# A change to a kernel

A Trainium2 kernel in Tile for eight cores. Each change is traced through the code before it is run; then its result is given, and at the end why.

## The inputs

From the reference program:

~~~python
D_MODEL = 1024
BATCH = 1
SEQ = 512
DEPTH = 2
N_A_LAYERS = DEPTH // 2
N_B_LAYERS = DEPTH - N_A_LAYERS
EPS = 1e-5
N_MOD = 9
D_FF = 2816
FFN_HALF = 0.5
SSM_EXPAND = 2
D_INNER = SSM_EXPAND * D_MODEL
SSM_HEADDIM = 64
SSM_HEADS = D_INNER // SSM_HEADDIM
SSM_GROUPS = 8
SSM_STATE = 128
CONV_WIDTH = 4
CHUNK = 128
CONV_DIM = D_INNER + 2 * SSM_GROUPS * SSM_STATE
IN_PROJ_DIM = D_INNER + CONV_DIM + SSM_HEADS
ATT_HEADS = 16
KV_HEADS = 4
HEAD_DIM = 64
WINDOW = 128
kernel_name = "yoco_mamba2_swa_sink_macaron_adaln"
~~~

The reference program's inputs, by name, type and shape, before any split over the cores:

~~~text
x: bfloat16 [1, 512, 1024]
c: bfloat16 [1, 1024]
ffn_norm_w: bfloat16 [2, 2, 1024]
ffn_w_gu: bfloat16 [2, 2, 1024, 5632]
ffn_w_down: bfloat16 [2, 2, 2816, 1024]
mod_w: bfloat16 [2, 1024, 9216]
mod_b: bfloat16 [2, 9216]
mix_norm_w: bfloat16 [2, 1024]
ssm_w_in: bfloat16 [1, 1024, 6176]
ssm_conv_w: bfloat16 [1, 4, 4096]
ssm_conv_b: bfloat16 [1, 4096]
ssm_dt_bias: bfloat16 [1, 32]
ssm_a_log: bfloat16 [1, 32]
ssm_d: bfloat16 [1, 32]
ssm_norm_w: bfloat16 [1, 2048]
ssm_w_out: bfloat16 [1, 2048, 1024]
kv_norm_w: bfloat16 [1024]
kv_mod_w: bfloat16 [1024, 2048]
kv_mod_b: bfloat16 [2048]
w_kv: bfloat16 [1024, 512]
b_kv: bfloat16 [512]
attn_w_q: bfloat16 [1, 1024, 1024]
attn_b_q: bfloat16 [1, 1024]
attn_sinks: bfloat16 [1, 16]
attn_w_o: bfloat16 [1, 1024, 1024]
attn_b_o: bfloat16 [1, 1024]
final_norm_w: bfloat16 [1024]
~~~

## The kernel

This version passes the check below.

~~~python
import einops
import numpy as np
from concourse import mybir
import concourse.bass as bass
from concourse.masks import make_identity
AF = mybir.ActivationFunctionType
OP = mybir.AluOpType
AX = mybir.AxisListType
BF = mybir.dt.bfloat16
HF = mybir.dt.float16
F32 = mybir.dt.float32
I32 = mybir.dt.int32
U16 = mybir.dt.uint16
ALL = ("core_a", "core_b", "hbm")
P = 128
EPS = 1e-5
DEPTH = 3
SEMS = 64
PW = 1000.0
XABUFS = 4
XA = 0.3
XB = 0.6
LN1, LN2 = 0.9406, -0.2518
YS = 1.0 / 256
NQ = 4
T = 128
def input_shard_spec():
    return {
        "c": (None, ALL),
        "mod_w": (None, ALL, None),
        "kv_mod_w": (ALL, None),
        "ffn_w_down": (None, None, ALL, None),
        "ssm_w_out": (None, ALL, None),
        "ssm_norm_w": (None, ALL),
        "ssm_dt_bias": (None, ALL),
        "ssm_a_log": (None, ALL),
        "ssm_d": (None, ALL),
        "attn_w_q": (None, None, ALL),
        "attn_b_q": (None, ALL),
        "attn_sinks": (None, ALL),
        "attn_w_o": (None, ALL, None),
    }
def kernel(tc, ins, outs):
    from contextlib import ExitStack
    with ExitStack() as es:
        _body(tc, ins, outs, es)
class Tl:
    def __init__(self, pool, shape, dt, name, psum=False, real=None, key=None):
        self.pool, self.shape, self.dt, self.name, self.psum, self.real = pool, shape, dt, name, psum, real
        row = np.empty([1] + list(shape[1:]), np.uint8)
        self.lo = row.__array_interface__["data"][0]
        self.arr = np.broadcast_to(row, shape)
        self.row = row
        self.acc = []
        self.ops = 0
        self.first = self.pe = None
        self.fin = 0.0
    def __getitem__(self, ix):
        return Vw(self, [("__getitem__", (ix,), {})], self.arr[ix], self.dt)
class Vw:
    def __init__(self, t, chain, arr, dt):
        self.t, self.chain, self.arr, self.dt = t, chain, arr, dt
    def _n(self, what, a, kw, arr, dt=None):
        return Vw(self.t, self.chain + [(what, a, kw)], arr, dt or self.dt)
    def __getitem__(self, ix):
        return self._n("__getitem__", (ix,), {}, self.arr[ix])
    def rearrange(self, pat, **kw):
        return self._n("rearrange", (pat,), kw, einops.rearrange(self.arr, pat, **kw))
    def unsqueeze(self, d):
        return self._n("unsqueeze", (d,), {}, np.expand_dims(self.arr, d))
    def to_broadcast(self, s):
        return self._n("to_broadcast", (s,), {}, np.broadcast_to(self.arr, s))
    def bitcast(self, dt):
        return self._n("bitcast", (dt,), {}, self.arr, dt)
    def span(self):
        a = self.arr
        if self.t.psum:
            return 0, self.t.row.size
        lo = a.__array_interface__["data"][0] - self.t.lo
        if lo < 0 or lo >= self.t.row.size:
            return 0, self.t.row.size
        return lo, lo + 1 + sum((n - 1) * s for n, s in zip(a.shape, a.strides))
    def real(self):
        r = self.t.real
        for what, a, kw in self.chain:
            r = getattr(r, what)(*a, **kw)
        return r
    def free(self):
        return int(np.prod(self.arr.shape[1:]))
def rl(x):
    return x.real() if isinstance(x, Vw) else x
class Op:
    __slots__ = ("eng", "dur", "fn", "pre", "suc", "left", "ready", "prio", "ix", "new", "tiles", "end", "vis", "res", "tab", "net", "start", "switch")
class Prog:
    SET = {AF.Silu: "S", AF.Exp: "E"}
    def __init__(self):
        self.ops = []
        self.prio = 0.0
        self.hold = ()
        self.pools = {}
        for e in ("tensor", "vector", "scalar", "gpsimd", "sync"):
            setattr(self, e, Eng(self, e))
    def tile(self, pool, shape, dt, name, bufs, psum=False):
        if name not in self.pools:
            self.pools[name] = [bufs, [(0.0, i) for i in range(bufs)],
                                [pool.tile(shape, dt, name=f"{name}_{i}") for i in range(bufs)]]
        t = Tl(pool, shape, dt, name, psum)
        t.key = name
        return t
    def add(self, eng, dur, fn, reads, writes, tab=None, net=None, after=()):
        o = Op()
        o.eng, o.dur, o.fn, o.tab, o.net = eng, dur, fn, tab, net
        o.prio, o.ix = self.prio, len(self.ops)
        o.pre, o.suc, o.new, o.tiles, o.res = {}, [], [], [], None
        acc = [(v, False) for v in reads] + [(v, True) for v in writes]
        for v, w in acc:
            lo, hi = v.span()
            for l2, h2, p, pw in v.t.acc:
                if (w or pw) and l2 < hi and lo < h2 and p is not o:
                    o.pre[p.ix] = p
        for v, w in acc:
            if not any(v.t is x for x in o.tiles):
                o.tiles.append(v.t)
                v.t.ops += 1
                if v.t.pool is not None:
                    if v.t.first is None:
                        v.t.first = o
                        o.new.append(v.t)
                    else:
                        o.pre[v.t.first.ix] = v.t.first
            lo, hi = v.span()
            if w:
                v.t.acc = [x for x in v.t.acc if not (lo <= x[0] and x[1] <= hi)]
            v.t.acc.append((lo, hi, o, w))
        for p in (*after, *self.hold):
            o.pre[p.ix] = p
        if eng == "tensor":
            t = writes[0].t
            if t.pe is not None:
                o.pre[t.pe.ix] = t.pe
            t.pe = o
        self.ops.append(o)
        return o
    def run(self, tc):
        ops = self.ops
        for o in ops:
            o.left = len(o.pre)
            o.ready = 0.0
            for p in o.pre.values():
                p.suc.append(o)
        for o in reversed(ops):
            o.end = o.dur + (sum(o.net) if o.net else 0.15) + max((p.end for p in o.suc), default=0.0)
        top = max(o.end for o in ops)
        for o in ops:
            o.prio = PW * o.prio + o.ix
        free = {e: 0.0 for e in ("tensor", "vector", "scalar", "gpsimd", "sync")}
        dma = [0.0]
        tab = "S"
        self.nc.scalar.preload_act_table_set("silu_and_others")
        cand = {e: [] for e in free}
        for o in ops:
            if not o.left:
                cand[o.eng].append(o)
        order = []
        while len(order) < len(ops):
            best = None
            for e, lst in cand.items():
                pick = None
                for o in lst:
                    t = max(free[e], o.ready)
                    ok = True
                    for tl in o.new:
                        slots = self.pools[tl.key][1]
                        if not slots:
                            ok = False
                            break
                        t = max(t, min(slots)[0])
                    if not ok:
                        continue
                    if o.tab and o.tab != tab:
                        t = t + 1.28
                    k = (t, o.prio, o.ix)
                    if pick is None:
                        pick = (k, o)
                    else:
                        (t2, p2, i2), o2 = pick
                        if t <= free[e] + 1e-9 and t2 <= free[e] + 1e-9 or abs(t - t2) < 0.05:
                            if (o.prio, o.ix) < (p2, i2):
                                pick = (k, o)
                        elif t < t2:
                            pick = (k, o)
                if pick and (best is None or pick[0][0] < best[0][0]):
                    best = pick
            if best is None:
                raise RuntimeError("no op can be placed: " + str([(e, [(o.ix, [t.name for t in o.new]) for o in l][:6]) for e, l in cand.items()]))
            (t, _, _), o = best
            e = o.eng
            cand[e].remove(o)
            for tl in o.new:
                slots = self.pools[tl.key][1]
                tl.slot = min(slots)[1]
                slots.remove(min(slots))
            o.switch = o.tab if o.tab and o.tab != tab else None
            tab = o.tab or tab
            o.start = t
            end = t + o.dur
            free[e] = end
            if o.net is not None:
                lag, busy, tail = o.net
                dma[0] = max(dma[0], end + lag) + busy
                vis = dma[0] + tail
            else:
                vis = end
            o.end = vis
            order.append(o)
            for tl in o.tiles:
                tl.ops -= 1
                tl.fin = max(tl.fin, vis)
                if tl.ops == 0 and tl.pool is not None:
                    self.pools[tl.key][1].append((tl.fin + 0.1, tl.slot))
            for s in o.suc:
                if o.net is not None:
                    r = vis
                elif s.eng == e:
                    r = vis + {"vector": 0.125, "scalar": 0.15, "tensor": 0.0, "gpsimd": 0.1, "sync": 0.0}[e]
                else:
                    r = vis + (0.2 if e == "tensor" else 0.15)
                s.ready = max(s.ready, r)
                s.left -= 1
                if not s.left:
                    cand[s.eng].append(s)
        order.sort(key=lambda o: (o.start, o.ix))
        for o in order:
            for tl in o.new:
                tl.real = self.pools[tl.key][2][tl.slot]
            if o.switch:
                self.nc.scalar.preload_act_table_set({"S": "silu_and_others", "E": "exp_and_others"}[o.switch])
            o.res = o.fn()
        self.total = max(o.end for o in ops)
class Eng:
    def __init__(self, prog, e):
        self.prog, self.e = prog, e
    def __getattr__(self, m):
        def call(*a, **kw):
            prog, e = self.prog, self.e
            views = [x for x in list(a) + list(kw.values()) if isinstance(x, Vw)]
            out = [kw[k] for k in ("out", "accum_out") if k in kw]
            if "out" not in kw:
                out.insert(0, a[0])
            out = [x for x in out if isinstance(x, Vw)]
            reads = [x for x in views if not any(x is y for y in out)]
            n = max(x.free() for x in views) if e != "tensor" else views[2].free() if len(views) > 2 else 1
            o0 = out[0]
            tab = None
            if e == "tensor":
                dur = max(n * 0.00052, 0.026) * (4 if views[1].dt == F32 else 1)
            elif e == "scalar":
                ps = any(x.t.psum for x in reads)
                dur = (0.05 if ps else 0.093) + 0.00084 * n + (0.093 if "accum_out" in kw else 0.0)
                tab = Prog.SET.get(a[2])
            elif e == "vector":
                half = all(x.dt not in (F32, I32) and not x.t.psum for x in views)
                ps = any(x.t.psum for x in views)
                if m == "scalar_tensor_tensor":
                    dur = 0.065 + 0.0012 * n
                elif m in ("tensor_scalar", "tensor_copy", "memset"):
                    dur = 0.065 + (0.00104 if ps else 0.00039 if half else 0.00077) * n
                    if isinstance(kw.get("scalar1"), Vw) and isinstance(kw.get("scalar2"), Vw):
                        dur += 0.12
                else:
                    dur = 0.065 + (0.00052 if half else 0.00104) * n
            else:
                dur = 0.1 + (0.0037 if m == "tensor_scalar" else 0.0019) * n
            nc = prog.nc
            def fn():
                return getattr(getattr(nc, e), m)(*[rl(x) for x in a], **{k: rl(v) for k, v in kw.items()})
            return prog.add(e, dur, fn, reads, out, tab)
        return call
def _body(tc, ins, outs, es):
    nc = tc.nc
    ins = {k: v[:] for k, v in ins.items()}
    G8 = [list(range(8))]
    cst = es.enter_context(tc.sbuf_pool(name="cst", bufs=1))
    psum = es.enter_context(tc.psum_pool(name="psum", bufs=1))
    R = Prog()
    R.nc = nc
    def ct(shape, dt, name):
        return Tl(None, shape, dt, name, real=cst.tile(shape, dt, name=name))
    def wt(shape, dt, name, bufs=3):
        return R.tile(cst, shape, dt, name, bufs)
    def gu_bank():
        return R.tile(psum, [P, 512], F32, "bk", 6, True)
    dn_bank = ms_bank = gu_bank
    def ex_bank():
        return R.tile(psum, [P, 512], F32, "ex", 2, True)
    R.prio = -10
    pid = nc.sync.partition_id()
    pida = nc.scalar.partition_id()
    chain = []
    def dma(eng, out, in_, after=None):
        def fn():
            d = getattr(nc, eng).dma_start(out=rl(out), in_=rl(in_))
            if after is not None:
                tc.add_manual_dep(d.ins, after.res.ins.name,
                                  mybir.DependencyInfo(mybir.DependencyClass.Sync, mybir.DependencyReason.DATA),
                                  reason="bounded load backlog")
            return d
        v = out if isinstance(out, Vw) else in_
        us = v.free() * P * 2 / 330e3
        return R.add(eng, 0.39, fn, [x for x in (in_,) if isinstance(x, Vw)], [x for x in (out,) if isinstance(x, Vw)],
                     net=(0.65, us, 0.9), after=[after] if after is not None else [])
    def dmas(eng, pairs, tile):
        def fn():
            for o, i in pairs:
                r = getattr(nc, eng).dma_start(out=rl(o), in_=i)
            return r
        us = sum(o.free() * o.arr.shape[0] for o, _ in pairs) * 2 / 330e3
        R.add(eng, 0.39 * len(pairs), fn, [], [tile], net=(0.65, us, 0.9))
    def load(out, in_):
        chain.append(dma("sync", out, in_, chain[-DEPTH] if len(chain) >= DEPTH + 1 else None))
    def load2(out, in_, n, ax):
        w = out.arr.shape[ax] // n
        for i in range(n):
            ix = (slice(None),) * ax + (slice(i * w, (i + 1) * w if i < n - 1 else out.arr.shape[ax]),)
            load(out[ix], in_[ix])
    c_sb = ct([P, 1], BF, name="c_sb")
    dma("scalar", c_sb[:], ins["c"].rearrange("o p -> p o"))
    modw = [ct([P, 9 * 1024], BF, name=f"modw{l}") for l in range(2)]
    kvmw = ct([P, 2048], BF, name="kvmw")
    load2(modw[0][:, 0:2048], ins["mod_w"][0, :, 0:2048], 2, 1)
    R.add("scalar", 0.97, lambda: None, [], [])
    R.add("sync", 0.95, lambda: None, [], [])
    def sndt():
        return wt([P, 8, 8, 16], HF, name="snd")
    def row1k(t, n):
        return t[0:n].bitcast(BF).rearrange("p a b c -> p (a b c)")
    xot = sndt()
    xo = row1k(xot, P)
    xpairs = [(xo[32 * t:32 * t + 16, :], ins["x"][0, bass.ds(pida * 16 + t * T, 16), :]) for t in range(NQ)]
    dmas("scalar", xpairs, xot[:])
    rowsA = ct([104, P], BF, name="rowsA")
    rowsB = ct([P, P], BF, name="rowsB")
    rows2 = ct([32, P], BF, name="rows2")
    mbr = ins["mod_b"].rearrange("l (j c) -> l j c", c=P)
    dmas("scalar", [(rowsA[0:72, :], mbr[0]),
                    (rowsA[72:104, :], ins["ffn_norm_w"].rearrange("a b (k c) -> (a b k) c", c=P))], rowsA[:])
    gu = []
    dn = []
    def load_gu(l, i):
        if l == 0:
            both = ct([P, 8 * 704 + 3 * 1024], BF, name=f"ffw{l}{i}")
        else:
            both = modw[i]
        w = both[:, 0:8 * 704].rearrange("p (k f) -> p k f", k=8)
        v = ins["ffn_w_gu"][l, i].rearrange("(k p) f -> p k f", p=P)
        for k0, k1 in ((0, 2), (2, 5), (5, 8)):
            load(w[:, k0:k1, 0:352], v[:, k0:k1, bass.ds(pid * 352, 352)])
            load(w[:, k0:k1, 352:704], v[:, k0:k1, bass.ds(pid * 352 + 2816, 352)])
        gu.append(both)
    def load_dn(l, i):
        d = gu[2 * l + i][:, 8 * 704:8 * 704 + 3 * 1024].rearrange("p (k f) -> p k f", k=3)
        load2(d[:, 0:2, :], ins["ffn_w_down"][l, i, 0:256, :].rearrange("(k p) d -> p k d", p=P), 2, 1)
        load(d[0:96, 2, :], ins["ffn_w_down"][l, i, 256:352, :])
        dn.append(d)
    load_gu(0, 0)
    load_dn(0, 0)
    load2(modw[0][:, 2048:5120], ins["mod_w"][0, :, 2048:5120], 3, 1)
    R.prio = 0.1
    pidq = pid
    dmas("sync", [(rowsB[0:72, :], mbr[1]),
                  (rowsB[72:88, :], ins["mix_norm_w"].rearrange("a (k c) -> (a k) c", c=P)),
                  (rowsB[88:96, :], ins["kv_norm_w"].rearrange("(k c) -> k c", c=P)),
                  (rowsB[96:112, :], ins["kv_mod_b"].rearrange("(k c) -> k c", c=P)),
                  (rowsB[112:120, :], ins["final_norm_w"].rearrange("(k c) -> k c", c=P)),
                  (rowsB[120:128, :], ins["attn_b_o"].rearrange("a (k c) -> (a k) c", c=P))], rowsB[:])
    R.prio = -10
    win = ct([P, 8, 772], BF, name="win")
    wi = ins["ssm_w_in"][0].rearrange("(k p) f -> p k f", p=P)
    load2(win[:, :, 260:516], wi[:, :, bass.ds(pid * 256 + 2048, 256)], 2, 1)
    load(win[:, :, 516:644], wi[:, :, bass.ds(pid * P + 4096, P)])
    load(win[:, :, 644:772], wi[:, :, bass.ds(pid * P + 5120, P)])
    load2(win[:, :, 0:256], wi[:, :, bass.ds(pid * 256, 256)], 2, 1)
    load(win[:, :, 256:260], wi[:, :, bass.ds(pid * 4 + 6144, 4)])
    R.prio = 0.1
    cw = ins["ssm_conv_w"][0]
    dma("sync", rows2[0:4, :], cw[:, bass.ds(pidq * 256, P)])
    dma("sync", rows2[4:8, :], cw[:, bass.ds(pidq * 256 + P, P)])
    dma("sync", rows2[8:12, :], cw[:, bass.ds(pidq * P + 2048, P)])
    dma("sync", rows2[12:16, :], cw[:, bass.ds(pidq * P + 3072, P)])
    cb = ins["ssm_conv_b"]
    cbrow = ct([1, 512], BF, name="cbrow")
    dma("sync", cbrow[:, 0:256], cb[:, bass.ds(pidq * 256, 256)])
    dma("sync", cbrow[:, 256:384], cb[:, bass.ds(pidq * P + 2048, P)])
    dma("sync", cbrow[:, 384:512], cb[:, bass.ds(pidq * P + 3072, P)])
    dma("sync", rows2[16:18, :], ins["ssm_norm_w"].rearrange("o (a c) -> (o a) c", a=2))
    dma("sync", rows2[18:19, :], ins["attn_b_q"])
    kvs = pid // 2
    for j in range(2):
        dma("sync", rows2[19:20, 64 * j:64 * j + 64], ins["b_kv"].unsqueeze(0)[:, bass.ds(kvs * 64, 64)])
    hv = ct([P, 4, 4], BF, name="hv")
    dma("sync", hv[:, 0, :], ins["ssm_dt_bias"].broadcast_to([P, 4]))
    dma("sync", hv[:, 1, :], ins["ssm_a_log"].broadcast_to([P, 4]))
    dma("sync", hv[:, 2, :], ins["ssm_d"].broadcast_to([P, 4]))
    dma("sync", hv[:, 3, 0:2], ins["attn_sinks"].broadcast_to([P, 2]))
    bv = ct([P, 64], BF, name="bv")
    dma("sync", bv[:], ins["b_kv"].unsqueeze(0)[:, bass.ds(kvs * 64 + 256, 64)].broadcast_to([P, 64]))
    R.prio = -10
    wout = ct([P, 2, 1024], BF, name="wout")
    load2(wout[:], ins["ssm_w_out"][0].rearrange("(k p) d -> p k d", p=P), 2, 1)
    load2(modw[0][:, 5120:9216], ins["mod_w"][0, :, 5120:9216], 4, 1)
    load2(modw[1][:], ins["mod_w"][1], 9, 1)
    load2(kvmw[:], ins["kv_mod_w"], 2, 1)
    load_gu(0, 1)
    load_dn(0, 1)
    wkk = ct([P, 8, P], BF, name="wkk")
    wv = ct([P, 8, 64], BF, name="wv")
    wkvv = ins["w_kv"].rearrange("(k p) f -> p k f", p=P)
    for j in range(2):
        load(wkk[:, :, 64 * j:64 * j + 64], wkvv[:, :, bass.ds(kvs * 64, 64)])
    load(wv[:], wkvv[:, :, bass.ds(kvs * 64 + 256, 64)])
    wq = ct([P, 8, P], BF, name="wq")
    load(wq[:], ins["attn_w_q"][0].rearrange("(k p) f -> p k f", p=P))
    wo = ct([P, 1024], BF, name="wo")
    load(wo[:], ins["attn_w_o"][0])
    ident = ct([P, P], BF, name="ident")
    R.add("gpsimd", 0.4, lambda: make_identity(nc, ident.real[:]), [], [ident[:]])
    ones = ct([P, P], BF, name="ones")
    R.vector.memset(ones[:], 1.0)
    tri = ct([P, P], BF, name="tri")
    R.gpsimd.affine_select(out=tri[:], in_=ones[:], compare_op=OP.is_ge, fill=0.0, base=0,
                            pattern=[[1, P]], channel_multiplier=-1)
    strict = ct([P, P], BF, name="strict")
    R.gpsimd.affine_select(out=strict[:], in_=ones[:], compare_op=OP.is_gt, fill=0.0, base=0,
                            pattern=[[-1, P]], channel_multiplier=1)
    tri32 = ct([P, P], F32, name="tri32")
    R.gpsimd.tensor_copy(tri32[:], tri[:])
    ones32 = ct([P, P], F32, name="ones32")
    R.gpsimd.tensor_copy(ones32[:], ones[:])
    Gt = [ct([P, 8, T], HF, name=f"G{h}") for h in range(NQ)]
    Gk = [ct([P, 8, T], HF, name=f"Gk{h}") for h in range(NQ)]
    Rt = [ct([P, 8, T], HF, name=f"R{h}") for h in range(NQ)]
    M1 = ct([P, 8, 16], F32, name="M1")
    M2 = ct([P, 8, 3], F32, name="M2")
    M3 = ct([P, 8, 15], F32, name="M3")
    M2g = ct([P, 8, 3], F32, name="M2g")
    M3g = ct([P, 8, 15], F32, name="M3g")
    cc = es.enter_context(tc.collective(
        replica_groups=G8, sems=SEMS,
        shared_outs=[t.real[:] for t in (*Gt, *Gk, *Rt, M1, M2, M3, M2g, M3g)]))
    semi = iter(cc.sems)
    def send(dst, src, dt, **how):
        s = next(semi)
        def fn():
            d, r = rl(dst), rl(src)
            if dt is not None:
                d, r = d.bitcast(dt), r.bitcast(dt)
            inc = cc.remote_dma_broadcast_einops(d, r, remote_sem=s, **how)
            cc.wait_inc(s, inc, acquire=[rl(dst)])
        size = dst.free() * (4 if dst.dt == F32 else 2)
        R.add("gpsimd", 0.06, fn, [src], [dst], net=(0.33, 0.000356 * size, 0.33))
    def a2a(dst, src):
        send(dst, src, None, rearrange="R P S F -> S P R F")
    def ag(dst, src, dt=U16):
        send(dst, src, dt, repeat="R P F -> S P R F")
    caf = ct([P, 1], F32, name="caf")
    R.scalar.activation(caf[:], c_sb[:], AF.Silu)
    ca = ct([P, 2], BF, name="ca")
    R.vector.tensor_copy(ca[:, 0:1], caf[:])
    R.vector.tensor_sub(ca[:, 1:2], caf[:], ca[:, 0:1])
    mod = ct([P, 20, 8], F32, name="mod")
    def mod_part(items, M, bank, Mg=None):
        n = len(items)
        ps = bank()
        for i, (w, col) in enumerate(items):
            for b in range(8):
                o = i * 8 + b if Mg is None else b * n + i
                R.tensor.matmul(ps[:, 2 * o:2 * o + 2], w[:, col + b * P: col + (b + 1) * P], ca[:], start=True, stop=True)
        snd = ct([P, 8 * n], F32, name=f"snd{n}")
        R.vector.tensor_reduce(out=snd[:], in_=ps[:, 0:16 * n].rearrange("p (o e) -> p o e", e=2), axis=AX.X, op=OP.add)
        if Mg is None:
            ag(M[:], snd[:], F32)
            red = ct([P, n, 8], F32, name=f"red{n}")
            R.vector.tensor_reduce(out=red[:].rearrange("p i b -> p (i b)"), in_=M[:].rearrange("p r f -> p f r"), axis=AX.X, op=OP.add)
            return red[:]
        a2a(M[:], snd[:].rearrange("p (s i) -> p s i", s=8))
        red = ct([P, n], F32, name=f"red{n}")
        R.vector.tensor_reduce(out=red[:], in_=M[:].rearrange("p r f -> p f r"), axis=AX.X, op=OP.add)
        ag(Mg[:], red[:], F32)
        return Mg[:].rearrange("p r i -> p i r")
    def transpose_rows(rw, n, name, bank=ms_bank):
        ps = bank()
        R.tensor.matmul(ps[:, 0:n], rw[0:n, :], ident[0:n, 0:n], start=True, stop=True)
        t = ct([P, n], F32, name=name)
        R.vector.tensor_copy(t[:], ps[:, 0:n])
        return t
    def blk(t, lo, n=1):
        v = t[:, lo * 8:(lo + n) * 8]
        return v.rearrange("p (j b) -> p j b", b=8) if n > 1 else v
    red1 = mod_part([(modw[0], 0), (modw[0], 1024)], M1, ms_bank)
    xT = ct([P, NQ, 8, 16], F32, name="xT")
    ps0 = []
    for q in range(NQ):
        pst = gu_bank()
        for b in range(8):
            R.tensor.matmul(pst[:, b * 16:(b + 1) * 16], xo[32 * q:32 * q + 16, b * P:(b + 1) * P], ident[32 * q:32 * q + 16, 32 * q:32 * q + 16], start=True, stop=True)
        pv = pst[:, 0:P].rearrange("p (b t) -> p b t", b=8)
        R.vector.tensor_copy(xT[:, q], pv)
        sq = wt([P, 8, 16], BF, name="sq")
        R.scalar.activation(sq[:], pv, AF.Square)
        p0 = gu_bank()
        for b in range(8):
            R.tensor.matmul(p0[:, 0:16], ones[:], sq[:, b, :], start=(b == 0), stop=(b == 7))
        ps0.append(p0)
    vecA = transpose_rows(rowsA, 104, "vecA")
    R.vector.tensor_add(mod[:, 0:2], red1, blk(vecA, 0, 2))
    amul = ct([P, 7, 8], F32, name="amul")
    R.vector.scalar_tensor_tensor(out=amul[:, 0], in0=mod[:, 1], scalar=1.0, in1=blk(vecA, 9), op0=OP.add, op1=OP.mult)
    gates = ct([P, 6, 8], F32, name="gates")
    def rsqrt_small(out, ss, n, scale, eps):
        p = out.arr.shape[0]
        K = (16.0 / 5.0) ** 2
        def w(nm, dt=F32):
            return wt([p, n], dt, name=f"rq_{nm}{n}_{p}")
        v = w("v")
        R.vector.tensor_scalar(out=v[:], in0=ss, scalar1=K * scale, scalar2=K * eps, op0=OP.mult, op1=OP.add)
        y = w("y")
        R.vector.tensor_scalar(out=y[:].bitcast(I32), in0=v[:].bitcast(I32), scalar1=-0.5, scalar2=float(0x5F3759DF) - 2.0 ** 31, op0=OP.mult, op1=OP.add)
        r = w("r")
        if n == 1:
            R.vector.tensor_scalar(out=r[:], in0=y[:], scalar1=v[:], scalar2=y[:], op0=OP.mult, op1=OP.mult)
        else:
            b = w("b")
            R.vector.tensor_mul(b[:], y[:], v[:])
            R.vector.tensor_mul(r[:], b[:], y[:])
        t1, t2 = w("t"), w("u")
        R.vector.scalar_tensor_tensor(out=t1[:], in0=r[:], scalar=-4.2, in1=r[:], op0=OP.add, op1=OP.mult)
        R.vector.scalar_tensor_tensor(out=t2[:], in0=t1[:], scalar=7.0, in1=r[:], op0=OP.add, op1=OP.mult)
        R.vector.scalar_tensor_tensor(out=out, in0=t2[:], scalar=-7.0, in1=y[:], op0=OP.add, op1=OP.mult)
    def tb(ap):
        return ap.unsqueeze(1).to_broadcast([P, 8, 16])
    def cb_(ap):
        return ap.unsqueeze(2).to_broadcast([P, 8, 16])
    def targets(stage, q):
        return [(stage, Gt[q])] + ([(6, Gk[q])] if stage == 3 else [])
    def scaled(stage, q, eng=None):
        out = []
        for st, dst in targets(stage, q):
            t = wt([P, 8, 16], F32, name="xa", bufs=XABUFS)
            (eng or R.gpsimd).tensor_mul(t[:], xT[:, q], cb_(amul[:, st]))
            out.append(t)
        return out
    def modulated(stage, q, xa, rs):
        for (st, dst), t in zip(targets(stage, q), xa):
            R.vector.tensor_mul(t[:], t[:], tb(rs))
            pay = wt([P, 8, 16], HF, name="pay")
            R.vector.tensor_add(pay[:], t[:], cb_(mod[:, (0, 3, 6, 9, 12, 15, 18)[st]]))
            if st in (1, 6):
                send(dst[:], pay[:], U16, repeat="R P B F -> S P B (R F)")
            else:
                ag(dst[:], pay[:].rearrange("p b t -> p (b t)"))
    def send_x(stage, q):
        xs = xT[:, q]
        sq = wt([P, 8, 16], BF, name="sq")
        R.scalar.activation(sq[:], xs, AF.Square)
        ps = ex_bank()
        if stage < 6:
            for b in range(8):
                R.tensor.matmul(ps[:, 0:16], ones[:], sq[:, b, :], start=(b == 0), stop=(b == 7))
            pend["f", q] = ps, scaled(stage, q)
            return
        for b in range(8):
            R.tensor.matmul(ps[0:16, 0:1], sq[:, b, :], ones[:, 0:1], start=(b == 0), stop=(b == 7))
        uf = wt([P, 8, 16], HF, name="uf")
        R.vector.tensor_mul(uf[:], xs, cb_(blk(vec["N"], 14)))
        pf = [dn_bank(), dn_bank()]
        for b in range(8):
            R.tensor.matmul(pf[b // 4][0:16, (b % 4) * P:(b % 4 + 1) * P], uf[:, b, :], ident[:], start=True, stop=True)
        pend["f", q] = ps, pf
    def send_h(stage, q):
        ps, more = pend.pop(("f", q))
        if stage < 6:
            rs = wt([P, 16], F32, name="rs")
            rsqrt_small(rs[:], ps[:, 0:16], 16, 1.0 / 1024, EPS)
            modulated(stage, q, more, rs[:])
            return
        rs = wt([16, 1], F32, name="rsf")
        rsqrt_small(rs[:], ps[0:16, 0:1], 1, 1.0 / 1024, EPS)
        pay = row1k(sndt(), 16)
        R.scalar.activation(pay[:, 0:512], more[0][0:16, :], AF.Copy, scale=rs[:])
        R.vector.tensor_scalar(out=pay[:, 512:1024], in0=more[1][0:16, :], scalar1=rs[:], scalar2=None, op0=OP.mult)
        fin = Gt[q][:].bitcast(BF).rearrange("p r d -> p (r d)")
        send(fin, pay, U16, repeat="R P F -> S (R P) F")
        dma("sync", outs[0][0, q * T:(q + 1) * T, :], fin)
    def reduce_update(g, q, bias=None):
        Rq = Rt[q]
        xs = xT[:, q]
        t4 = wt([P, 4, T], HF, name="t4", bufs=2)
        R.vector.tensor_add(t4[:], Rq[:, 0:4, :], Rq[:, 4:8, :])
        t2 = wt([P, 2, T], HF, name="t2")
        R.vector.tensor_add(t2[:], t4[:, 0:2, :], t4[:, 2:4, :])
        ys = wt([P, 8, 16], F32, name="ys")
        R.vector.tensor_add(ys[:].rearrange("p b t -> p (b t)"), t2[:, 0, :], t2[:, 1, :])
        if bias is not None:
            R.vector.tensor_add(ys[:], ys[:], cb_(bias))
        R.vector.tensor_mul(ys[:], ys[:], cb_(gates[:, g]))
        R.vector.tensor_add(xs, ys[:], xs)
    def gb(G, k):
        return G[:, :, k * 16:(k + 1) * 16]
    def gs(G, k):
        return G[:, k, :]
    def proj(o, w, lo, m, G, gb):
        for k in range(8):
            R.tensor.matmul(o, w[:, k, lo:lo + m], gb(G, k), start=(k == 0), stop=(k == 7))
    pend = {}
    def partial_out(q, wblocks, act):
        pend[q] = (wblocks, act)
    def finish_out(q):
        wblocks, act = pend.pop(q)
        snd = sndt()
        nk = len(act)
        for pr in range(2):
            pd = dn_bank()
            for j in range(4):
                for k in range(nk):
                    R.tensor.matmul(pd[:, j * T:(j + 1) * T], wblocks(k, 4 * pr + j), act[k], start=(k == 0), stop=(k == nk - 1))
            R.scalar.activation(snd[:, :, 4 * pr:4 * pr + 4, :], pd[:].rearrange("p (b s t) -> p s b t", b=4, s=8), AF.Copy)
        a2a(Rt[q][:], snd[:].rearrange("p s b t -> p s (b t)"))
    def ffn(f, q):
        w = gu[f]
        pg, pu = gu_bank(), gu_bank()
        for ps, base in ((pg, 0), (pu, 352)):
            for t in range(3):
                for k in range(8):
                    lo = k * 704 + base + t * P
                    R.tensor.matmul(ps[:, t * T:(t + 1) * T], w[:, lo:lo + P], gb(Gt[q], k), start=(k == 0), stop=(k == 7))
        s = wt([P, 3, T], F32, name="s", bufs=2)
        R.scalar.activation(s[:], pg[:, 0:384].rearrange("p (t c) -> p t c", t=3), AF.Silu)
        act = wt([P, 3, T], HF, name="act")
        R.vector.tensor_mul(act[:], s[:], pu[:, 0:384].rearrange("p (t c) -> p t c", t=3))
        ms = [P, P, 96]
        partial_out(q, lambda k, d: dn[f][0:ms[k], k, d * P:(d + 1) * P], [act[0:ms[k], k, :] for k in range(3)])
    for q in range(NQ):
        rs = wt([P, 16], F32, name="rs")
        rsqrt_small(rs[:], ps0[q][:, 0:16], 16, 1.0 / 1024, EPS)
        modulated(0, q, scaled(0, q, R.vector if q == 0 else R.gpsimd), rs[:])
    mb = {}
    vec = {}
    def mamba_setup():
        vecB = transpose_rows(rows2, 20, "vecB")
        mb["vecB"] = vecB
        dgc = ct([P, 16, P], BF, name="dgc")
        for i in range(16):
            R.vector.tensor_scalar(out=dgc[:, i, :], in0=ident[:], scalar1=vecB[:, i:i + 1], scalar2=0.5, op0=OP.mult, op1=OP.mult)
        mb["dgc"] = dgc
        mb["half"] = ct([1, T], BF, name="half")
        R.vector.memset(mb["half"][:], 0.5)
        hvf = ct([P, 4, 4], F32, name="hvf")
        R.vector.tensor_copy(hvf[:, 0:3, :], hv[:, 0:3, :])
        R.vector.tensor_copy(hvf[:, 3, 0:2], hv[:, 3, 0:2])
        mb["hvf"] = hvf
        Dd = ct([P, 4, P], BF, name="Dd")
        for i in range(4):
            R.vector.tensor_scalar(out=Dd[:, i, :], in0=ident[:], scalar1=hvf[:, 2, i:i + 1], scalar2=YS, op0=OP.mult, op1=OP.mult)
        mb["Dd"] = Dd
        mb["tp"] = [ct([P, 4, T + 3], HF, name=f"tp{h}") for h in range(NQ)]
        R.vector.memset(mb["tp"][0][:, :, 0:3], 0.0)
        mb["aneg"] = ct([P, 4], F32, name="aneg")
        mb["state"] = [ct([P, 256], F32, name=f"st{i}") for i in range(2)]
        mb["stateb"] = [ct([P, 256], HF, name=f"stb{i}") for i in range(2)]
    def heads(ap):
        return ap.rearrange("p (h c) -> p h c", h=4)
    def bc(ap):
        return ap.unsqueeze(2).to_broadcast([P, 4, 64])
    def mamba(q):
        vecB, dgc, tp = mb["vecB"], mb["dgc"], mb["tp"]
        pz = gu_bank()
        for k in range(8):
            R.tensor.matmul(pz[:, 0:260], gs(Gt[q], k), win[:, k, 0:260], start=(k == 0), stop=(k == 7))
        thz = wt([P, 256], F32, name="thz", bufs=2)
        R.scalar.activation(thz[:], pz[:, 0:256], AF.Tanh, scale=0.5)
        zs = wt([P, 256], F32, name="zs", bufs=2)
        R.vector.scalar_tensor_tensor(out=zs[:], in0=thz[:], scalar=1.0, in1=pz[:, 0:256], op0=OP.add, op1=OP.mult)
        v = wt([P, 4], F32, name="dtv")
        R.vector.tensor_add(v[:], pz[:, 256:260], hv[:, 0, :])
        nv = wt([P, 4], F32, name="dtn")
        R.vector.scalar_tensor_tensor(out=nv[:], in0=v[:], scalar=-1.0, in1=v[:], op0=OP.mult, op1=OP.min)
        ev = wt([P, 4], F32, name="dte")
        e0 = R.scalar.activation(ev[:], nv[:], AF.Exp)
        if q == 0:
            R.hold = (e0,)
            R.scalar.activation(mb["aneg"][:], hv[:, 1, :], AF.Exp)
            R.hold = ()
            R.vector.tensor_scalar(out=mb["aneg"][:], in0=mb["aneg"][:], scalar1=-1.0, scalar2=None, op0=OP.mult)
        z0 = wt([P, 4], F32, name="dt0")
        R.vector.tensor_scalar(out=z0[:], in0=ev[:], scalar1=LN2, scalar2=LN1, op0=OP.mult, op1=OP.add)
        z1 = wt([P, 4], F32, name="dt1")
        R.vector.tensor_mul(z1[:], z0[:], ev[:])
        ez = wt([P, 4], F32, name="dtez")
        R.scalar.activation(ez[:], z1[:], AF.Exp)
        num = wt([P, 4], F32, name="dtnum")
        R.vector.scalar_tensor_tensor(out=num[:], in0=ev[:], scalar=1.0, in1=ez[:], op0=OP.add, op1=OP.subtract)
        den = wt([P, 4], F32, name="dtden")
        R.vector.scalar_tensor_tensor(out=den[:], in0=ev[:], scalar=1.0, in1=ez[:], op0=OP.add, op1=OP.add)
        rden = wt([P, 4], F32, name="dtrd")
        R.vector.reciprocal(rden[:], den[:])
        qt = wt([P, 4], F32, name="dtqt")
        R.vector.tensor_mul(qt[:], num[:], rden[:])
        lv = wt([P, 4], F32, name="dtl")
        R.vector.scalar_tensor_tensor(out=lv[:], in0=qt[:], scalar=2.0, in1=z1[:], op0=OP.mult, op1=OP.add)
        dt = wt([P, 4], F32, name="dt")
        R.vector.scalar_tensor_tensor(out=dt[:], in0=v[:], scalar=0.0, in1=lv[:], op0=OP.max, op1=OP.add)
        a = wt([P, 4], F32, name="dta")
        R.vector.tensor_mul(a[:], dt[:], mb["aneg"][:])
        pcs = ms_bank()
        for o, w in ((0, tri32), (4, ones32)):
            R.tensor.matmul(pcs[:, o:o + 4], w[:], a[:], start=True, stop=True)
        d3 = wt([P, 3, 4], F32, name="d3")
        R.vector.tensor_copy(d3[:, 0:2], pcs[:, 0:8].rearrange("p (a h) -> p a h", a=2))
        R.vector.tensor_sub(d3[:, 2], d3[:, 1], d3[:, 0])
        dx = wt([P, 3, 4], F32, name="dx")
        R.scalar.activation(dx[:], d3[:], AF.Exp)
        dtd = wt([P, 4], F32, name="dtd")
        R.vector.tensor_mul(dtd[:], dt[:], dx[:, 2])
        Ts = wt([P, 4, P], HF, name="Ts", bufs=2)
        pseg = gu_bank()
        for hd in range(4):
            R.vector.tensor_scalar(out=Ts[:, hd, :], in0=strict[:], scalar1=a[:, hd:hd + 1], scalar2=None, op0=OP.mult)
            R.tensor.matmul(pseg[:, hd * P:(hd + 1) * P], Ts[:, hd, :], tri[:], start=True, stop=True)
        L = wt([P, 4, P], HF, name="L", bufs=2)
        R.scalar.activation(L[:], pseg[:].rearrange("p (h l) -> p h l", h=4), AF.Exp)
        pxb = gu_bank()
        for j in range(4):
            proj(pxb[:, j * T:(j + 1) * T], win, 260 + j * P, P, Gt[q], gs)
        R.scalar.activation(tp[q][:, :, 3:3 + T], pxb[:].rearrange("p (j t) -> p j t", j=4), AF.Copy)
        if q:
            R.vector.tensor_copy(tp[q][:, :, 0:3], tp[q - 1][:, :, T:T + 3])
        pc = dn_bank()
        for j in range(4):
            for k in range(4):
                R.tensor.matmul(pc[:, j * T:(j + 1) * T], dgc[:, 4 * j + k, :], tp[q][:, j, k:k + T], start=(k == 0), stop=False)
            R.tensor.matmul(pc[:, j * T:(j + 1) * T], cbrow[:, j * P:(j + 1) * P], mb["half"][:], start=False, stop=True)
        cv = wt([P, 4, T], HF, name="cv")
        th = wt([P, 512], F32, name="th", bufs=2)
        R.scalar.activation(th[:], pc[:], AF.Tanh)
        R.vector.scalar_tensor_tensor(out=cv[:].rearrange("p j t -> p (j t)"), in0=th[:], scalar=1.0, in1=pc[:], op0=OP.add, op1=OP.mult)
        ptk = gu_bank()
        for i in range(3):
            R.tensor.matmul(ptk[:, i * P:(i + 1) * P], cv[:, i, :], ident[:], start=True, stop=True)
        xt = wt([P, 384], HF, name="xt")
        R.scalar.activation(xt[:], ptk[:, 0:384], AF.Copy)
        X = wt([P, 4, 64], HF, name="X")
        R.gpsimd.tensor_mul(X[:], heads(xt[:, 0:256]), bc(dt[:]))
        pcb = ms_bank()
        R.tensor.matmul(pcb[:, 0:P], cv[:, 2, :], cv[:, 3, :], start=True, stop=True)
        CB = wt([P, P], HF, name="CB")
        R.vector.scalar_tensor_tensor(out=CB[:], in0=pcb[:, 0:P], scalar=YS, in1=tri[:], op0=OP.mult, op1=OP.mult)
        Mt = wt([P, 4, P], HF, name="Mt", bufs=2)
        R.vector.tensor_mul(Mt[:], L[:], CB[:].unsqueeze(1).to_broadcast([P, 4, P]))
        py = gu_bank()
        for hd in range(4):
            o = py[:, hd * 64:(hd + 1) * 64]
            R.tensor.matmul(o, mb["Dd"][:, hd, :], xt[:, hd * 64:(hd + 1) * 64], start=True, stop=False)
            R.tensor.matmul(o, Mt[:, hd, :], X[:, hd, :], start=False, stop=True)
        y2 = wt([P, 256], F32, name="y2", bufs=2)
        if q:
            R.tensor.matmul(py[:, 256:512], cv[:, 3, :], mb["stateb"][(q + 1) % 2][:], start=True, stop=True)
            yo = wt([P, 256], F32, name="yo", bufs=3)
            R.vector.tensor_mul(heads(yo[:]), heads(py[:, 256:512]), bc(dx[:, 0]))
            R.vector.tensor_add(y2[:], py[:, 0:256], yo[:])
            R.gpsimd.tensor_mul(y2[:], y2[:], zs[:])
        else:
            R.vector.tensor_mul(y2[:], py[:, 0:256], zs[:])
        if q < NQ - 1:
            Xd = wt([P, 4, 64], HF, name="Xd")
            R.gpsimd.tensor_mul(Xd[:], heads(xt[:, 0:256]), bc(dtd[:]))
            pst_ = ms_bank()
            R.tensor.matmul(pst_[:, 0:256], xt[:, 256:384], Xd[:].rearrange("p h c -> p (h c)"), start=True, stop=True)
            st, so = mb["state"][q % 2], mb["state"][(q + 1) % 2]
            if q == 0:
                R.vector.tensor_copy(st[:], pst_[:, 0:256])
            else:
                tm = wt([P, 256], F32, name="yo", bufs=3)
                R.gpsimd.tensor_mul(heads(tm[:]), heads(so[:]), bc(dx[:, 1]))
                R.vector.tensor_add(st[:], pst_[:, 0:256], tm[:])
            R.scalar.activation(mb["stateb"][q % 2][:], st[:], AF.Copy, scale=YS)
        sqm = wt([P, 256], BF, name="sqm", bufs=1)
        ssg = wt([P, 1], F32, name="ssg")
        R.scalar.activation(sqm[:], y2[:], AF.Square, accum_out=ssg[:])
        gr = wt([P, 1], F32, name="gr")
        rsqrt_small(gr[:], ssg[:], 1, 1.0 / 256, EPS * YS * YS * 4.0)
        yn = wt([P, 256], HF, name="yn")
        R.scalar.activation(yn[:], y2[:], AF.Copy, scale=gr[:])
        pyt = ms_bank()
        for i in range(2):
            R.tensor.matmul(pyt[:, i * P:(i + 1) * P], yn[:, i * P:(i + 1) * P], ident[:], start=True, stop=True)
        ynT = wt([P, 2, P], HF, name="ynT")
        for i in range(2):
            R.scalar.activation(ynT[:, i, :], pyt[:, i * P:(i + 1) * P], AF.Copy, scale=vecB[:, 16 + i:17 + i])
        partial_out(q, lambda k, d: wout[:, k, d * P:(d + 1) * P], [ynT[:, 0, :], ynT[:, 1, :]])
    at = {}
    def attn_setup():
        m = ct([P, 256], BF, name="mask")
        R.gpsimd.memset(m[:], 0.0)
        R.gpsimd.affine_select(out=m[:, 0:P], in_=m[:, 0:P], compare_op=OP.is_gt, fill=-1e30, base=0, pattern=[[1, P]], channel_multiplier=-1)
        R.gpsimd.affine_select(out=m[:, P:256], in_=m[:, P:256], compare_op=OP.is_ge, fill=-1e30, base=0, pattern=[[-1, P]], channel_multiplier=1)
        at["mask"] = m
        at["kT"] = ct([P, 512], HF, name="kT")
        at["qz"] = [ct([P, 2, T], HF, name=f"qz{i}") for i in range(NQ)]
        for z in at["qz"]:
            R.gpsimd.memset(z[:], 0.0)
        at["v"] = ct([P, NQ, 64], HF, name="v")
    def kv(q):
        pk = gu_bank()
        proj(pk[:, 0:T], wkk, 0, P, Gk[q], gs)
        for k in range(8):
            R.tensor.matmul(pk[:, T:T + 64], gs(Gk[q], k), wv[:, k, :], start=(k == 0), stop=(k == 7))
        R.vector.tensor_scalar(out=at["kT"][:, q * T:(q + 1) * T], in0=pk[:, 0:T], scalar1=mb["vecB"][:, 19:20], scalar2=None, op0=OP.add)
        R.vector.tensor_add(at["v"][:, q, :], pk[:, T:T + 64], bv[:])
    def attn(n):
        pq = gu_bank()
        proj(pq[:, 0:T], wq, 0, P, Gt[n], gb)
        qT = at["qz"][n]
        for hd in range(2):
            r = slice(64 * hd, 64 * hd + 64)
            R.vector.tensor_scalar(out=qT[r, hd, :], in0=pq[r, 0:T], scalar1=mb["vecB"][r, 18:19], scalar2=None, op0=OP.add)
        k0 = max(n - 1, 0)
        nk = n + 1 - k0
        w = nk * P
        ps = gu_bank()
        for hd in range(2):
            o = ps[:, hd * w:(hd + 1) * w]
            R.tensor.matmul(o, qT[:, hd, :], at["kT"][:, k0 * P:(n + 1) * P], start=True, stop=False)
            R.tensor.matmul(o, ident[:], at["mask"][:, 256 - w:256], start=False, stop=True)
        psv = ps[:, 0:2 * w].rearrange("p (h k) -> p h k", h=2)
        sink = mb["hvf"][:, 3, 0:2]
        mx = wt([P, 2], F32, name="mx")
        R.vector.tensor_reduce(out=mx[:], in_=psv, axis=AX.X, op=OP.max)
        m = wt([P, 2], F32, name="m")
        R.vector.scalar_tensor_tensor(out=m[:], in0=mx[:], scalar=0.125, in1=sink, op0=OP.mult, op1=OP.max)
        nm = wt([P, 2], F32, name="nm")
        R.vector.tensor_scalar(out=nm[:], in0=m[:], scalar1=-1.0, scalar2=None, op0=OP.mult)
        sm = wt([P, 2], F32, name="sm")
        R.vector.tensor_sub(sm[:], sink, m[:])
        es_ = wt([P, 2], F32, name="es_")
        R.scalar.activation(es_[:], sm[:], AF.Exp)
        pe = wt([P, 4, P], HF, name="L", bufs=2)[:].rearrange("p a b -> p (a b)").rearrange("p (h k) -> p h k", h=2)
        den = wt([P, 2], F32, name="den")
        for hd in range(2):
            R.scalar.activation(pe[:, hd, 0:w], psv[:, hd, :], AF.Exp, bias=nm[:, hd:hd + 1], scale=0.125, accum_out=den[:, hd:hd + 1])
        R.vector.tensor_add(den[:], den[:], es_[:])
        rd = wt([P, 2], F32, name="rd")
        R.vector.reciprocal(rd[:], den[:])
        pn = wt([P, 4, P], HF, name="Mt", bufs=2)[:].rearrange("p a b -> p (a b)").rearrange("p (h k) -> p h k", h=2)
        for hd in range(2):
            R.vector.tensor_scalar(out=pn[:, hd, 0:w], in0=pe[:, hd, 0:w], scalar1=rd[:, hd:hd + 1], scalar2=None, op0=OP.mult)
        pt = gu_bank()
        for hd in range(2):
            for kb in range(nk):
                j = hd * nk + kb
                R.tensor.matmul(pt[:, j * P:(j + 1) * P], pn[:, hd, kb * P:(kb + 1) * P], ident[:], start=True, stop=True)
        pT = wt([P, 4, P], HF, name="Ts", bufs=2)
        R.scalar.activation(pT[:, 0:2 * nk, :], pt[:, 0:2 * w].rearrange("p (j q) -> p j q", q=P), AF.Copy)
        po = ms_bank()
        for hd in range(2):
            for kb in range(nk):
                R.tensor.matmul(po[64 * hd:64 * hd + 64, 0:P], at["v"][:, k0 + kb, :], pT[:, hd * nk + kb, :], start=(kb == 0), stop=(kb == nk - 1))
        oT = wt([P, T], HF, name="oT")
        R.vector.tensor_copy(oT[:], po[:, 0:P])
        partial_out(n, lambda k, d: wo[:, d * P:(d + 1) * P], [oT[:]])
    def mods2():
        red2 = mod_part([(modw[0], 1024 * j) for j in range(2, 5)], M2, ms_bank, M2g)
        vec["N"] = transpose_rows(rowsB, P, "vecN")
        R.vector.tensor_add(mod[:, 2:5], red2, blk(vecA, 2, 3))
        gate_amul([(0, 2, 0.5)], [(1, 4, blk(vec["N"], 9))])
    def gate_amul(gs, ams):
        for g, col, sc in gs:
            R.vector.tensor_scalar(out=gates[:, g], in0=mod[:, col], scalar1=sc, scalar2=None, op0=OP.mult)
        for st, scc, nv in ams:
            R.vector.scalar_tensor_tensor(out=amul[:, st], in0=mod[:, scc], scalar=1.0, in1=nv, op0=OP.add, op1=OP.mult)
    def mods3():
        items = [(modw[0], 1024 * j) for j in range(5, 9)] + [(modw[1], 1024 * j) for j in range(9)] + [(kvmw, 0), (kvmw, 1024)]
        red3 = mod_part(items, M3, ms_bank, M3g)
        vN = vec["N"]
        R.vector.tensor_add(mod[:, 5:9], red3[:, 0:4], blk(vecA, 5, 4))
        R.vector.tensor_add(mod[:, 9:18], red3[:, 4:13], blk(vN, 0, 9))
        R.vector.tensor_add(mod[:, 18:20], red3[:, 13:15], blk(vN, 12, 2))
        gate_amul([(1, 5, 1.0), (2, 8, 0.5), (3, 11, 0.5), (4, 14, 1.0), (5, 17, 0.5)],
                  [(2, 7, blk(vecA, 10)), (3, 10, blk(vecA, 11)), (4, 13, blk(vN, 10)), (5, 16, blk(vecA, 12)), (6, 19, blk(vN, 11))])
    ffn_ = [0, None, 1, 2, None, 3]
    def compute(stage, q):
        if stage == 1:
            mamba(q)
        elif stage == 4:
            attn(q)
        else:
            ffn(ffn_[stage], q)
            if stage == 3:
                kv(q)
    slots = [(stage, q) for stage in range(6) for q in range(NQ)]
    for n, (stage, q) in enumerate(slots):
        R.prio = n
        compute(stage, q)
        finish_out(q)
        if n == 0:
            R.prio = 0.5
            mods2()
            R.prio = 0.2
            mamba_setup()
        if n == 2:
            R.prio = 3.5
            mods3()
            attn_setup()
            for i in range(2):
                load_gu(1, i)
                load_dn(1, i)
        R.prio = n + XA
        reduce_update(stage, q, bias=blk(vec["N"], 15) if stage == 4 else None)
        send_x(stage + 1, q)
        R.prio = n + XB
        send_h(stage + 1, q)
    with tc.manual_schedule():
        R.run(tc)
    print("estimate", R.total)
~~~

## The check

Each version is built for the chip and then run in the instruction-level simulator with its race detector on. The run must end, and the outputs must be finite and agree with the reference within bounds. A version can fail by a data race, a semaphore race, a deadlock, NaN or inf, wrong values, a read of memory that it has not written, or a refusal by the build. The simulator fills memory that was never written with NaN and refuses most reads of bytes that still belong to an earlier tile. Tile gives a tile its slot at its first write; tiles of one tag take their slots in the order in which the code first writes them, while other ready work may be reordered; a deadlock over slots is found when the kernel is built.

## Change 1, to the kernel above

~~~diff
--- before.py
+++ after.py
@@ -309,10 +309,10 @@
         us = v.free() * P * 2 / 330e3
         return R.add(eng, 0.39, fn, [x for x in (in_,) if isinstance(x, Vw)], [x for x in (out,) if isinstance(x, Vw)],
                      net=(0.65, us, 0.9), after=[after] if after is not None else [])
-    def dmas(eng, pairs, tile):
+    def dmas(eng, pairs, tile, view=lambda o: o):
         def fn():
             for o, i in pairs:
-                r = getattr(nc, eng).dma_start(out=rl(o), in_=i)
+                r = getattr(nc, eng).dma_start(out=view(rl(o)), in_=i)
             return r
         us = sum(o.free() * o.arr.shape[0] for o, _ in pairs) * 2 / 330e3
         R.add(eng, 0.39 * len(pairs), fn, [], [tile], net=(0.65, us, 0.9))
@@ -327,7 +327,7 @@
     dma("scalar", c_sb[:], ins["c"].rearrange("o p -> p o"))
     modw = [ct([P, 9 * 1024], BF, name=f"modw{l}") for l in range(2)]
     kvmw = ct([P, 2048], BF, name="kvmw")
-    load2(modw[0][:, 0:2048], ins["mod_w"][0, :, 0:2048], 2, 1)
+    load(modw[0][:, 0:2048], ins["mod_w"][0, :, 0:2048])
     R.add("scalar", 0.97, lambda: None, [], [])
     R.add("sync", 0.95, lambda: None, [], [])
     def sndt():
@@ -336,13 +336,13 @@
         return t[0:n].bitcast(BF).rearrange("p a b c -> p (a b c)")
     xot = sndt()
     xo = row1k(xot, P)
-    xpairs = [(xo[32 * t:32 * t + 16, :], ins["x"][0, bass.ds(pida * 16 + t * T, 16), :]) for t in range(NQ)]
-    dmas("scalar", xpairs, xot[:])
+    xq = ins["x"][0].rearrange("(q r t) d -> r q t d", r=8, t=16)[bass.ds(pida, 1)].rearrange("r q t d -> (r q) t d")
+    dmas("scalar", [(xo, xq)], xot[:], lambda o: o.rearrange("(q u) d -> q u d", q=NQ)[:, 0:16])
     rowsA = ct([104, P], BF, name="rowsA")
     rowsB = ct([P, P], BF, name="rowsB")
     rows2 = ct([32, P], BF, name="rows2")
     mbr = ins["mod_b"].rearrange("l (j c) -> l j c", c=P)
-    dmas("scalar", [(rowsA[0:72, :], mbr[0]),
+    dmas("sync", [(rowsA[0:72, :], mbr[0]),
                     (rowsA[72:104, :], ins["ffn_norm_w"].rearrange("a b (k c) -> (a b k) c", c=P))], rowsA[:])
     gu = []
     dn = []
@@ -366,6 +366,7 @@
     load_dn(0, 0)
     load2(modw[0][:, 2048:5120], ins["mod_w"][0, :, 2048:5120], 3, 1)
     R.prio = 0.1
+    R.hold = (chain[6],)
     pidq = pid
     dmas("sync", [(rowsB[0:72, :], mbr[1]),
                   (rowsB[72:88, :], ins["mix_norm_w"].rearrange("a (k c) -> (a k) c", c=P)),
@@ -374,6 +375,7 @@
                   (rowsB[112:120, :], ins["final_norm_w"].rearrange("(k c) -> k c", c=P)),
                   (rowsB[120:128, :], ins["attn_b_o"].rearrange("a (k c) -> (a k) c", c=P))], rowsB[:])
     R.prio = -10
+    R.hold = ()
     win = ct([P, 8, 772], BF, name="win")
     wi = ins["ssm_w_in"][0].rearrange("(k p) f -> p k f", p=P)
     load2(win[:, :, 260:516], wi[:, :, bass.ds(pid * 256 + 2048, 256)], 2, 1)
@@ -382,6 +384,7 @@
     load2(win[:, :, 0:256], wi[:, :, bass.ds(pid * 256, 256)], 2, 1)
     load(win[:, :, 256:260], wi[:, :, bass.ds(pid * 4 + 6144, 4)])
     R.prio = 0.1
+    R.hold = (chain[8],)
     cw = ins["ssm_conv_w"][0]
     dma("sync", rows2[0:4, :], cw[:, bass.ds(pidq * 256, P)])
     dma("sync", rows2[4:8, :], cw[:, bass.ds(pidq * 256 + P, P)])
@@ -405,6 +408,7 @@
     bv = ct([P, 64], BF, name="bv")
     dma("sync", bv[:], ins["b_kv"].unsqueeze(0)[:, bass.ds(kvs * 64 + 256, 64)].broadcast_to([P, 64]))
     R.prio = -10
+    R.hold = ()
     wout = ct([P, 2, 1024], BF, name="wout")
     load2(wout[:], ins["ssm_w_out"][0].rearrange("(k p) d -> p k d", p=P), 2, 1)
     load2(modw[0][:, 5120:9216], ins["mod_w"][0, :, 5120:9216], 4, 1)
@@ -640,6 +644,7 @@
         ms = [P, P, 96]
         partial_out(q, lambda k, d: dn[f][0:ms[k], k, d * P:(d + 1) * P], [act[0:ms[k], k, :] for k in range(3)])
     for q in range(NQ):
+        R.prio = -10 + 0.1 * q
         rs = wt([P, 16], F32, name="rs")
         rsqrt_small(rs[:], ps0[q][:, 0:16], 16, 1.0 / 1024, EPS)
         modulated(0, q, scaled(0, q, R.vector if q == 0 else R.gpsimd), rs[:])
~~~

### Trace

1. The diff, in order.
- `dmas` gains `view`, applied to `rl(o)` only when the DMA is emitted.
- `modw[0][:, 0:2048]` becomes one `load`, so `chain` has one entry fewer.
- The four x loads become one DMA. Its source is `xq`, and its destination is `xo` through `"(q u) d -> q u d"` and `[:, 0:16]`.
- The `rowsA` pair moves from `scalar` to `sync`.
- `R.hold = (chain[6],)` covers the `rowsB` group, then is cleared.
- `R.hold = (chain[8],)` covers the small loads from `rows2` to `bv`, then is cleared.
- `R.prio = -10 + 0.1 * q` is set in the stage 0 loop.
- No semaphore, pool tag, PSUM tile or size changes.

2. `view` default. Is every other caller unchanged? `lambda o: o` returns the real access pattern, so the `rowsA` and `rowsB` groups get the same destinations. The recorded write stays `[tile]`, the whole `xot[:]`, and readers are ordered after it through `v.t.acc`. `us` becomes 1024*128*2/330e3 = 0.79, up from 64 rows' worth (0.40). That alters the estimate only.

3. Single load of 2048 columns. The tile slice is [128, 2048] and the source `mod_w[0, :, 0:2048]` is a [128, 2048] shard. Both reads in `red1` (columns 0 to 1023 and 1024 to 2047) overlap the span of this write, so they get it in `pre`. One descriptor run is 4096 bytes per partition, far from 65,535 descriptors per engine.

4. Chain indices. Entry 0 is `modw`, 1 to 6 are the six loads of `load_gu(0, 0)`, 7 to 9 are `load_dn(0, 0)`, and 10 to 12 are the three pieces of columns 2048 to 5119. At the first hold the length is 13, so `chain[6]` exists. At the second hold `chain[8]` also exists. `dma` returns the `Op` from `R.add`, and `add` does `o.pre[p.ix] = p`, so the type fits.

5. Can the holds form a cycle? Both name earlier ops, and the chain loads name older chain entries (`chain[-DEPTH]`, with DEPTH 3). No chain load reads `rowsB`, `rows2`, `hv` or `bv`. Every edge points to a lower `ix`, so the graph stays acyclic. Both holds are cleared before the next `load`.

6. Does the manual dependency still find its target? `after.res.ins.name` needs the older op emitted first. The older op ends at least 0.39 later than it starts, its successor's `ready` is its `vis`, and `order.sort` goes by start. The older `fn` therefore runs first.

7. `rowsA` on sync. The sources are static slices, so no register of the wrong engine is used. `rowsA[0:72]` and `[72:104]` are 104 rows in all. `transpose_rows(rowsA, 104, ...)` reads them through the tile and waits for that group op. In the simulator, completion is ordered by the semaphores Tile makes, not by queue order. `pida` comes from the scalar engine and the x DMA stays on `scalar`, so that pairing holds.

8. x source values. `x[0]` is [512, 1024], and `"(q r t) d -> r q t d"` with r=8, t=16 gives q=4 and shape [8, 4, 16, 1024]. The steps are 16384, 131072, 1024 and 1. `[bass.ds(pida, 1)]` leaves [1, 4, 16, 1024] at offset pida*16384. Merging `(r q)` puts a count-1 dimension in front of q, giving [4, 16, 1024]. Row (q, t) is 128q + 16*pida + t. The old form at t=q read rows pida*16 + 128q onward, the same rows for q=0, 1, 2 and 3. Does the builder's merge accept a count-1 dimension whose step is not 4*131072? That code is not printed. The merge is mathematically valid, since the r index is always 0.

9. x destination. `xo` is [128, 1024] BF over 2048 bytes per partition (8*8*16 half floats). Split with q=4 it is [4, 32, 1024], and `[:, 0:16]` gives [4, 16, 1024]. In flat meaning, (q, u) is partition 32q+u, exactly what `xo[32 * q:32 * q + 16, ...]` reads. Partitions 32q+16 to 32q+31 remain unwritten and unread.

10. Is that destination legal for a DMA? Dim 0 steps 32 partitions and dim 1 steps one whole partition. The Trainium skill's DMA page warns that an SBUF-side pattern whose non-leading dimension steps partitions builds and runs but mis-addresses on the chip, because partitions come from dim 0 alone. It exempts a destination walked through a DGE shape register, and the printed lines do not show which form this DMA takes. On silicon, rows u=1 to 15 might land beyond the row in partitions 0, 32, 64 and 96. If the simulator applied this rule, partitions 1 to 15 would be unwritten and the x matmuls would read NaN fill. The page describes it as building and running, with no refusal. Whether the simulator copies by flat pattern meaning is not printed. This stays open as the main risk. The 64 rows of 1024 elements match on both sides, and a slowest dimension of 4 only limits the engines used.

11. Stage 0 priorities. The q values are now -10, -9.9, -9.8 and -9.7, times PW plus ix. Can slots lock? `bk` has 6. The mod bank plus four `ps0` banks make 5, leaving one for `pst` or `vecA`. Each `ps0` is released by the first `tensor_scalar` of `rsqrt_small`, which needs no `vecA`. `rs` has 3 slots. The fourth waits for a `modulated` multiply, which needs `amul` and thus `vecA`, and `vecA` can get a bank. `xa` has 4 slots for four tiles. No new wait closes a loop. After the loop, `R.prio` stays at -9.7, but only definitions follow until `R.prio = n`.

12. Collective order. `semi` is consumed in program order by `send`, outside `fn`, so the semaphore of each send is unchanged. The schedule is computed identically on all cores, because `pid` does not enter it.

13. Weighing. The holds, priorities, queue move and merged weight load all close on dependency lines. The riskiest new access is the split-partition destination of the x DMA. Its flat meaning matches the reader `xo[32 * q:32 * q + 16, ...]`, which closes it if the simulator follows the pattern as written. If not, the first failure would be a read of unwritten memory in the x transposes. The forecast is a pass, with clear doubt from step 10.

Verdict before the run: it passes the check (chance of passing: 64 in 100).

### Result

The version read memory that it had not written, or went out of bounds.

~~~text
concourse.bass_interp.WorkerFailure: Worker process crashed during simulation: 2 (exit code 1), 3 (exit code 1), 4 (exit code 1), 6 (exit code 1), 7 (exit code 1), 8 (exit code 1)
Worker 2 raised ValueError: snd_0_108: access pattern [[32768, 4], [1, 16384]] at element offset 0, with 2-byte elements, spans bytes [0, 32768) of each partition, counted from the tensor's first byte there, but the tensor's bytes there are [0, 2048). On trn2 a run past the end does not wrap into the next partition: it lands on whatever is allocated after the tensor in the same one. Keep the access inside the tensor, or allocate one tensor that covers the whole range
(The other workers' errors are in this exception's `raised`, and on stderr.)
~~~

## Trying a fix

Step 10 found it: in `snd_0_108`, step 32768 is 32 rows of 1024, and rows times columns became a 16384-element run inside one partition of 2048 bytes. A repair must keep q off the partitions; storage shared with the later `dgc` and `tp` keeps one DMA.

~~~diff
--- before.py
+++ after.py
@@ -335,8 +335,8 @@
     def row1k(t, n):
         return t[0:n].bitcast(BF).rearrange("p a b c -> p (a b c)")
-    xot = sndt()
-    xo = row1k(xot, P)
-    xq = ins["x"][0].rearrange("(q r t) d -> r q t d", r=8, t=16)[bass.ds(pida, 1)].rearrange("r q t d -> (r q) t d")
-    dmas("scalar", [(xo, xq)], xot[:], lambda o: o.rearrange("(q u) d -> q u d", q=NQ)[:, 0:16])
+    xw = ct([P, 16 * P + NQ * 4 * (T + 3)], BF, name="xw")
+    xo = xw[0:16, 0:NQ * 1024].rearrange("p (q d) -> p q d", q=NQ)
+    xq = ins["x"][0].rearrange("(q r t) d -> r t q d", r=8, t=16)[bass.ds(pida, 1)].rearrange("r t q d -> (r t) q d")
+    dmas("scalar", [(xo, xq)], xo)
     rowsA = ct([104, P], BF, name="rowsA")
     rowsB = ct([P, P], BF, name="rowsB")
@@ -507,5 +507,5 @@
         pst = gu_bank()
         for b in range(8):
-            R.tensor.matmul(pst[:, b * 16:(b + 1) * 16], xo[32 * q:32 * q + 16, b * P:(b + 1) * P], ident[32 * q:32 * q + 16, 32 * q:32 * q + 16], start=True, stop=True)
+            R.tensor.matmul(pst[:, b * 16:(b + 1) * 16], xo[:, q, b * P:(b + 1) * P], ident[0:16, 0:16], start=True, stop=True)
         pv = pst[:, 0:P].rearrange("p (b t) -> p b t", b=8)
         R.vector.tensor_copy(xT[:, q], pv)
@@ -654,5 +654,5 @@
         vecB = transpose_rows(rows2, 20, "vecB")
         mb["vecB"] = vecB
-        dgc = ct([P, 16, P], BF, name="dgc")
+        dgc = xw[:, 0:16 * P].rearrange("p (i c) -> p i c", i=16)
         for i in range(16):
             R.vector.tensor_scalar(out=dgc[:, i, :], in0=ident[:], scalar1=vecB[:, i:i + 1], scalar2=0.5, op0=OP.mult, op1=OP.mult)
@@ -668,5 +668,6 @@
             R.vector.tensor_scalar(out=Dd[:, i, :], in0=ident[:], scalar1=hvf[:, 2, i:i + 1], scalar2=YS, op0=OP.mult, op1=OP.mult)
         mb["Dd"] = Dd
-        mb["tp"] = [ct([P, 4, T + 3], HF, name=f"tp{h}") for h in range(NQ)]
+        w0, tw = 16 * P, 4 * (T + 3)
+        mb["tp"] = [xw[:, w0 + h * tw:w0 + (h + 1) * tw].bitcast(HF).rearrange("p (j t) -> p j t", j=4) for h in range(NQ)]
         R.vector.memset(mb["tp"][0][:, :, 0:3], 0.0)
         mb["aneg"] = ct([P, 4], F32, name="aneg")
~~~

The destination now takes 16 partitions from dim 0 and 4096 of 4144 elements along each row; q and row t still select row 128q + 16*pida + t. The merge of r and t has matching steps. `dgc` and `tp` keep their total size and are written after the transposes through tracked overlaps. Risks are the half-float view of part of a tile, the permuted source, and a second fault hidden by the first in the holds or queue move. A pass is likelier. Chance of passing: 82 in 100.

The patched version passed the check.

The run confirms that one x DMA with partitions only in dim 0 passes; it was not run on a chip. The patch cures the fault. It gives up an overlap: writes of `dgc` and `tp` now wait for the x data and transposes in `xw`. No caller passes the argument `view` any more. "A repair must keep q off the partitions" is too strong: four DMAs, one per q, would also do. Nor is it the shared storage that keeps one DMA: laying q along the row does that. Sharing saves a separate tile of 8192 bytes per partition, and whether such a tile would fit was not run.

## Why change 1 failed

Only dim 0 of an SBUF operand selects partitions; every later dim steps along one partition. The Trainium skill's page on DMA bandwidth and descriptors says so, and the message counts the later dimension as bytes [0, 32768) of each partition. Before the change, each slice `xo[32 * t:32 * t + 16, :]` had its 16 partitions in dim 0.

A chip would be harmed: the skill says such a pattern builds, runs and puts data in unrelated SBUF bytes (not run here). Its exemption for a DGE shape register finds no support in this static view.

The trace in hindsight. Step 10 found the right line and rule, then left it open: "Whether the simulator copies by flat pattern meaning is not printed". Step 13 turned that into a pass by letting the flat meaning in step 9 close it. Flat meaning is exactly what the cited rule denies to a later dimension that steps partitions.

The printed code and the cited rule sufficed to show the access wrong, though not which way the simulator would report it. The bytes that the later dimensions cover could be compared with those of a `snd` tile before any run.

Step 10 also predicted NaN fill read by the x matmuls. The run was refused earlier, at the DMA's own bounds. The exemption was raised although the destination view holds only constants; the runtime value `pida` is in the source alone.

Step 2 also errs in saying that `us` alters the estimate only: it enters `dma[0]`, `vis` and the `ready` times, so it can change the order in which ops are emitted. That did not cause this failure. The counts that hold are 0.79 and 0.40 in step 2, the chain indices in step 4 and the source rows in step 8. The patched version keeps the holds, the priorities, the queue move and the merged weight load, and passes with them.

To carry over. When several DMAs are merged by splitting the partition axis of an SBUF operand, check that only dim 0 steps partitions, and compare the bytes of the later dimensions with the tile's bytes per partition.
